# A change to a kernel

A Trainium2 kernel in Tile. Each change is traced through the code before it is run; then its result is given, and at the end why.

## The inputs

From the reference program:

~~~python
D_MODEL = 1024
BATCH = 1
SEQ = 256
DEPTH = 2
GRID_W = 64
CTX_LEN = 256
N_MIXERS = 2
N_EVEN = (DEPTH + 1) // 2
N_ODD = DEPTH // 2
CHUNK = 128
A_WIDTH = D_MODEL
A_GROUPS = 16
A_GROUP_CH = A_WIDTH // A_GROUPS
HEAD_DIM = 64
N_Q_HEADS = D_MODEL // HEAD_DIM
N_KV_HEADS = 4
Q_PER_KV = N_Q_HEADS // N_KV_HEADS
QKV_WIDTH = (N_Q_HEADS + 2 * N_KV_HEADS) * HEAD_DIM
WINDOW = 128
BLOCK = 128
ROPE_BASE = 10000.0
D_FF = (7 * D_MODEL) // 2
N_EXPERTS = 8
TOP_K = 2
EPS = 1e-6
NEG_INF = -1e30
kernel_name = 'hybrid_chunkmlp_swa_moe_dit'
_first_inputs = setup_inputs
_narrow_inputs = setup_inputs
~~~

The reference program's inputs, by name, type and shape:

~~~text
x: float32 [1, 256, 1024]
c: float32 [1, 1024]
ctx: float32 [1, 256, 1024]
c_ctx: float32 [1024]
ada_w: float32 [2, 1024, 6144]
ada_b: float32 [2, 6144]
norm_g: float32 [2, 2, 1024]
final_g: float32 [1024]
a_w_in: float32 [1, 1024, 2048]
a_v_g: float32 [1, 1024]
a_v_b: float32 [1, 1024]
a_w_s: float32 [1, 16, 128, 128]
a_b_s: float32 [1, 16, 128]
a_w_out: float32 [1, 1024, 1024]
b_w_qkv: float32 [1, 1024, 1536]
b_sink: float32 [1, 16]
b_w_out: float32 [1, 1024, 1024]
ffn_w_gate: float32 [1, 1024, 3584]
ffn_w_up: float32 [1, 1024, 3584]
ffn_w_down: float32 [1, 3584, 1024]
moe_w_router: float32 [1, 1024, 8]
moe_w_gate: float32 [1, 8, 1024, 3584]
moe_w_up: float32 [1, 8, 1024, 3584]
moe_w_down: float32 [1, 8, 3584, 1024]
~~~

## The kernel

This version passes the check below. Parts that the changes do not touch are left out, as marked.

~~~python
import numpy as np
import concourse.bass as bass
import concourse.tile as tile
from concourse import mybir
import concourse._compat as _compat
def _quiet(msg, *args, **kwargs):
    pass
_compat.warn_once_per_call_stack = _quiet
_compat.log.warn_once_per_call_stack = _quiet
F32 = mybir.dt.float32
F32R = mybir.dt.float32r
I32 = mybir.dt.int32
AF = mybir.ActivationFunctionType
OP = mybir.AluOpType
AX = mybir.AxisListType
PSUM = bass.MemoryType.PSUM
P = 128
D = 1024
DT = D // P
T = 512
HD = 64
NQ = 16
NKV = 4
DFF = 3584
FT = DFF // P
NE = 8
EPS = 1e-6
NEG = -1e30
GROUPS = 16
UNIT = 2048
NX = 3
CST = {}
def constants():
    i = np.arange(P)
    parts = []
    off = 0
    def add(name, a):
        nonlocal off
        a = np.asarray(a, np.float32).reshape(P, -1)
        CST[name] = (off, off + a.shape[1])
        off += a.shape[1]
        parts.append(a)
    add("ident", np.eye(P))
    add("before", i[:, None] < i[None, :])
    add("ones", np.ones((P, P)))
    add("iota", np.broadcast_to(i[None, :], (P, P)))
    add("mask0", np.where(i[None, :] <= i[:, None], 0.0, NEG))
    add("mask1", np.where(i[None, :] >= i[:, None], 0.0, NEG))
    e = np.arange(NE)
    add("lower", np.broadcast_to((e[None, :] < e[:, None]).reshape(1, -1), (P, NE * NE)))
    half = 16
    inv = (np.float32(10000.0) ** (-np.arange(half, dtype=np.float32) / np.float32(half))).astype(np.float32)
    cos = np.zeros((256, 64), np.float32)
    sin = np.zeros((256, 64), np.float32)
    for a, pos in ((0, np.arange(256) // 64), (1, np.arange(256) % 64)):
        ang = pos.astype(np.float32)[:, None] * inv[None, :]
        c, s = np.cos(ang), np.sin(ang)
        cos[:, 32 * a:32 * a + 16] = c
        cos[:, 32 * a + 16:32 * a + 32] = c
        sin[:, 32 * a:32 * a + 16] = -s
        sin[:, 32 * a + 16:32 * a + 32] = s
    add("cos", cos.reshape(2, P, 64).transpose(1, 0, 2))
    add("sin", sin.reshape(2, P, 64).transpose(1, 0, 2))
    return np.ascontiguousarray(np.concatenate(parts, axis=1))
CONST = constants()
def body(tc, nc, I, out, dbg=None):
    ctxs = []
    def pool(**kw):
        return tc.tile_pool(**kw)
    V, A, PE = nc.vector, nc.scalar, nc.tensor
    from contextlib import ExitStack
    top = ExitStack()
    with top:
        con = top.enter_context(pool(name="con", bufs=1))
        psp = top.enter_context(pool(name="psum", bufs=1, space=PSUM))
        wst = top.enter_context(pool(name="wst", bufs=3))
        hpool = tc.tile_pool(name="hpool", bufs=1, side="right")
        hp = hpool.__enter__()
        cur = {}
        class Phase:
            def __init__(self, name, hi, lo):
                self.p = pool(name=name, bufs=1, reuse_waits="tile")
                self.n = (hi, lo)
            def __enter__(self):
                cur["p"] = self.p.__enter__()
                cur["n"] = self.n
                return cur["p"]
            def __exit__(self, *a):
                return self.p.__exit__(*a)
        def s2(bufs):
            cur["s2"] = bufs
        def s2t(dt=F32):
            return cur["p"].tile([P, 512], dt, name="s2", bufs=cur["s2"])
        def mm_ps(dt=F32):
            return psp.tile([P, 512], dt, name="mm", bufs=6)
        def tp_ps(dt=F32):
            return psp.tile([P, 512], dt, name="tp", bufs=2)
        def split(hi, lo, src):
            A.copy(hi, src)
            V.tensor_sub(lo, src, hi)
        def load_unit(src, shape):
            cur["i"] = cur.get("i", 0) + 1 if "x" in cur else -7
            if cur["i"] >= 0 and cur["i"] % (3 + NX) < NX:
                t = cur["x"].tile([P, UNIT], F32, name="wst2")
            else:
                t = wst.tile([P, UNIT], F32, name="wst")
            v = t.rearrange("p (a b) -> p a b", b=shape[1])
            nc.sync.dma_start(v, src)
            return v
        def weights(src, shape):
            v = load_unit(src, shape)
            hi = cur["p"].tile([P, UNIT], F32R, name="whi", bufs=cur["n"][0]).rearrange("p (a b) -> p a b", b=shape[1])
            lo = cur["p"].tile([P, UNIT], F32R, name="wlo", bufs=cur["n"][1]).rearrange("p (a b) -> p a b", b=shape[1])
            split(hi, lo, v)
            return hi, lo
        class Stream:
            def __init__(self, units):
                self.units = list(units)
                self.ready = []
            def ahead(self, n):
                while self.units and len(self.ready) < n:
                    self.ready.append(weights(*self.units.pop(0)))
            def take(self, look=1):
                self.ahead(1)
                r = self.ready.pop(0)
                self.ahead(look)
                return r
        def by_rows(W, r0, k, c0, n):
            return W[r0:r0 + k * P, c0:c0 + n].rearrange("(k p) n -> p k n", p=P), (k, n)
        def mm3(ps, sh, sl, mh, ml, start, stop):
            PE.matmul(ps, sh, mh, start=start, stop=False)
            PE.matmul(ps, sh, ml, start=False, stop=False)
            PE.matmul(ps, sl, mh, start=False, stop=stop)
        phase = Phase("dense", 2, 2)
        ph = phase.__enter__()
        s2(8)
        NB = 6
        SLOT = 4096 + 64
        def slot(dt, pattern, **kw):
            t = ph.tile([P, SLOT], dt, name="b16", bufs=NB)
            return t[:, :4096].rearrange(pattern, **kw)
        cst = con.tile([P, CONST.shape[1]], F32, name="cst")
        xtok = {}
        cc = s2t()[0:32, :P]
        nc.sync.dma_start(cc[0:8, :], I["c"].rearrange("o (k p) -> (o k) p", p=P))
        nc.sync.dma_start(cc[8:16, :], I["c_ctx"].rearrange("(k p) -> k p", p=P))
        nc.sync.dma_start(cc[16:32, :], I["a_b_s"].rearrange("o g p -> (o g) p"))
        nc.sync.dma_start(cst, I["consts"])
        vec = s2t()[:, :P]
        nc.sync.dma_start(vec[0:96, :], I["ada_b"].rearrange("l (k p) -> (l k) p", p=P))
        nc.sync.dma_start(vec[96:128, :], I["norm_g"].rearrange("l n (k p) -> (l n k) p", p=P))
        sinkb = con.tile([P, NQ], F32, name="sinkb")
        nc.sync.dma_start(sinkb, I["b_sink"].to_broadcast([P, NQ]))
        def C(name):
            a, b = CST[name]
            return cst[:, a:b]
        ident = C("ident")
        ones = C("ones")
        epst = con.tile([P, 1], F32, name="epst")
        V.memset(epst, EPS)
        hT = hp.tile([P, DT, T], F32, name="hT")
        for i, n in enumerate(("x", "ctx")):
            u = load_unit(I[n][0].rearrange("(c p) d -> p c d", p=P), (2, D))
            for c in range(2):
                xtok[2 * i + c] = u[:, c, :]
        cs = s2t()[0:32, :P]
        A.activation(cs[0:16, :], cc[0:16, :], AF.Silu)
        cT32 = con.tile([P, DT, 32], F32, name="cT32")
        V.memset(cT32, 0.0)
        pt = tp_ps()
        PE.transpose(pt[:, 0:16], cs[0:16, :], ident[0:16, 0:16])
        V.tensor_copy(cT32[:, :, 0:2], pt[:, 0:16].rearrange("p (s k) -> p k s", s=2))
        pt = tp_ps()
        PE.transpose(pt[:, 0:P], vec, ident)
        vecT = con.tile([P, P], F32, name="vecT")
# ... lines 176 to 178 left out
        bsT = con.tile([P, 32], F32, name="bsT")
        pt = tp_ps()
        PE.transpose(pt[:, 0:32], cc, ident[0:32, 0:32])
        V.tensor_copy(bsT, pt[:, 0:32])
        for c in range(4):
            for h in range(2):
                pt = tp_ps()
                for d in range(4):
                    PE.transpose(pt[:, d * P:(d + 1) * P], xtok[c][:, (4 * h + d) * P:(4 * h + d + 1) * P], ident)
                src = pt.rearrange("p (d t) -> p d t", d=4)
                dst = hT[:, 4 * h:4 * h + 4, c * P:(c + 1) * P]
                if h:
                    A.copy(dst, src)
                else:
                    V.tensor_copy(dst, src)
        vv = slot(F32, "p (t c) -> p t c", t=4)
        rB0 = con.tile([P, T], F32, name="rb", bufs=1)
        r0 = con.tile([P, 3, 4], F32, name="r0")
        half = con.tile([P, 4], F32, name="half")
        V.memset(half, -0.5)
        def rpow(out_, in_):
            nc.gpsimd.tensor_tensor(out_, in_, half[:, :in_.shape[-1]], op=OP.pow)
        for i in range(2):
            for c in (2 * i, 2 * i + 1):
                A.activation(vv[:, c, :], xtok[c], AF.Square, accum_out=r0[:, 0, c:c + 1])
            cs_ = slice(2 * i, 2 * i + 2)
            V.tensor_scalar(r0[:, 1, cs_], r0[:, 0, cs_], 1.0 / D, EPS, op0=OP.mult, op1=OP.add)
            rpow(r0[:, 2, cs_], r0[:, 1, cs_])
            dg = s2t()
            for c in (0, 1):
                V.tensor_scalar(dg[:, c * P:(c + 1) * P], ident, r0[:, 2, 2 * i + c:2 * i + c + 1], None, op0=OP.mult)
            pr = mm_ps()
            PE.matmul(pr[:, :256], ones, dg[:, :256], start=True, stop=True)
            V.tensor_copy(rB0[:, 256 * i:256 * i + 256], pr[:, :256])
        identr = con.tile([P, P], F32R, name="identr")
        V.tensor_copy(identr, ident)
        maskr = con.tile([P, 2, P], F32R, name="maskr")
        V.tensor_copy(maskr[:, 0, :], C("mask0"))
        V.tensor_copy(maskr[:, 1, :], C("mask1"))
        modT = [con.tile([P, 48, 2], F32, name=f"modT{l}") for l in range(2)]
        G = [[con.tile([P, DT, 2], F32, name=f"G{l}{n}") for n in range(2)] for l in range(2)]
        g2row = con.tile([P, D], F32, name="g2row")
        def ada_first():
            sv = I["ada_w"][0].rearrange("(k p) (m d c) -> p k m d c", p=P, m=6, d=DT)
            for d in range(DT):
                t = wst.tile([P, UNIT], F32, name="wst")
# ... lines 225 to 244 left out
        def ada(l, cg):
            ps = mm_ps()
            for k in range(DT):
                u = load_unit(I["ada_w"][l, k * P:(k + 1) * P, cg * UNIT:(cg + 1) * UNIT].unsqueeze(1), (1, UNIT))
                for j in range(4):
                    PE.matmul(ps[32 * j:32 * j + 32, :], cT32[:, k, :], u[:, 0, 512 * j:512 * j + 512],
                              start=(k == 0), stop=(k == DT - 1))
                if k < DT - 1:
                    yield
            ev = s2t()
            V.tensor_copy(ev, ps)
            pt = tp_ps()
            for m in range(4):
                PE.transpose(pt[:, m * P:(m + 1) * P], ev[:, m * P:(m + 1) * P], ident)
            dst = modT[l][:, cg * 16:(cg + 1) * 16, :].rearrange("p (j m) s -> p m j s", j=4)
            src = pt.rearrange("p (m j s) -> p m j s", m=4, j=4)
            bias = adabT[:, l, cg * 16:(cg + 1) * 16].rearrange("p (j m) -> p m j", j=4)
            for s in range(2):
                V.tensor_add(dst[:, :, :, s], src[:, :, :, s], bias)
            n = {0: 0, 2: 1}.get(cg)
            if n is not None:
                sc = modT[l][:, (8, 32)[n]:(16, 40)[n], :]
                for s in range(2):
                    V.scalar_tensor_tensor(G[l][n][:, :, s], sc[:, :, s], 1.0, ngT[:, l, n, :], op0=OP.add, op1=OP.mult)
            if l == 1 and cg == 2:
                nc.sync.dma_start(g2row, I["ada_b"][1:2, 5 * D:6 * D].to_broadcast([P, D]))
                for j in (2, 3):
                    pb = mm_ps()
                    row = s2t()[:, :P]
                    V.memset(row, 0.0)
                    V.memset(row[32 * j:32 * j + 1, :], 1.0)
                    PE.matmul(pb, row, ev, start=True, stop=True)
                    V.tensor_add(g2row[:, (j - 2) * 512:(j - 1) * 512], pb, g2row[:, (j - 2) * 512:(j - 1) * 512])
            yield
        feeders = []
        def feed(n=1):
            while n > 0 and feeders:
                try:
                    next(feeders[0])
                    n -= 1
                except StopIteration:
                    feeders.pop(0)
        def mod(l, i, d, s):
            return modT[l][:, 8 * i + d, s:s + 1]
        nacc = con.tile([P, 2, 256], F32, name="nacc")
        HS = (slice(0, 256), slice(256, 512))
        def stat(d, h):
            if d == 0:
                A.activation(nacc[:, h, :], hT[:, 0, HS[h]], AF.Square)
                return
            sq = s2t()
            A.activation(sq[:, :256], hT[:, d, HS[h]], AF.Square)
            V.tensor_add(nacc[:, h, :], nacc[:, h, :], sq[:, :256])
        def rnorm(h):
            ps = mm_ps()
            for c in range(2):
                PE.matmul(ps[:, c:c + 1], nacc[:, h, c * P:(c + 1) * P], ones[:, 0:1], start=True, stop=True)
            r = con.tile([P, 2, 2], F32, name="rn", bufs=2)
            V.tensor_scalar(r[:, 0, :], ps[:, 0:2], 1.0 / D, EPS, op0=OP.mult, op1=OP.add)
            rpow(r[:, 1, :], r[:, 0, :])
            dg = s2t()
            for c in range(2):
                V.tensor_scalar(dg[:, c * P:(c + 1) * P], ident, r[:, 1, c:c + 1], None, op0=OP.mult)
            pr = mm_ps()
            PE.matmul(pr[:, :256], ones, dg[:, :256], start=True, stop=True)
            rb = rB0[:, HS[h]]
            V.tensor_copy(rb, pr[:, :256])
            return rb
        def modulated(l, n, d, h, rb, dst=None):
            tmp = s2t()
            V.tensor_mul(tmp[:, :256], hT[:, d, HS[h]], rb)
            hn = s2t()[:, :256] if dst is None else dst
            A.activation(hn, tmp[:, :256], AF.Identity, bias=mod(l, 3 * n, d, h), scale=G[l][n][:, d, h:h + 1])
            return hn
        def hn_tiles():
            return [slot(F32R, "p (d t) -> p d t", d=DT) for _ in range(2)]
        def norm_split(l, n, h, rb, hi, lo):
            for d in range(DT):
                split(hi[:, d, HS[h]], lo[:, d, HS[h]], modulated(l, n, d, h, rb))
        def residual(d, ps, l, i, h):
            V.scalar_tensor_tensor(hT[:, d, HS[h]], ps, mod(l, i, d, h), hT[:, d, HS[h]], op0=OP.mult, op1=OP.add)
        def project(hi, lo, toks, evict, before=None, nfeed=0, look=1):
            ps = {}
            for k in range(DT):
                if before is not None:
                    before(k)
                if k % 4 == 0:
                    wh, wl = stream.take(look)
                    feed(nfeed)
                for t in toks:
                    if k == 0:
                        ps[t] = mm_ps()
                    ts = slice(t * P, (t + 1) * P)
                    mm3(ps[t], hi[:, k, ts], lo[:, k, ts], wh[:, k % 4, :], wl[:, k % 4, :], k == 0, k == DT - 1)
            for t in toks:
                evict(t, ps[t])
        Win, Wo, Wq, Wp = I["a_w_in"][0], I["a_w_out"][0], I["b_w_qkv"][0], I["b_w_out"][0]
        Wg, Wu, Wd = I["ffn_w_gate"][0], I["ffn_w_up"][0], I["ffn_w_down"][0]
        plan = [by_rows(Win, 512 * kh, 4, c0, 512) for c0 in (1024, 1536, 0, 512) for kh in range(2)]
        plan += [by_rows(Wo, 0, 8, 256 * b, 256) for b in range(4)]
        for g in range(8):
            if g < 7:
                plan += [by_rows(W, 0, 8, 512 * g + 256 * fh, 256) for W in (Wg, Wu) for fh in range(2)]
            if g > 0:
                plan += [by_rows(Wd, 512 * (g - 1), 4, 512 * dg, 512) for dg in range(2)]
        plan += [by_rows(Wq, 512 * kh, 4, c0, 512) for c0 in (0, 1024, 512) for kh in range(2)]
        plan += [by_rows(Wp, 0, 8, 256 * b, 256) for b in range(4)]
        stream = Stream(plan)
        hn_hi, hn_lo = hn_tiles()
        vs_hi, vs_lo = (slot(F32R, "p (t c) -> p t c", t=4) for _ in range(2))
        ut = slot(F32, "p (t c) -> p t c", t=4)
        first = ada_first()
        def first_norm(d):
            next(first)
            tmp = s2t()
            V.tensor_mul(tmp, hT[:, d, :], rB0)
            hn = s2t()
            for h in range(2):
                A.activation(hn[:, HS[h]], tmp[:, HS[h]], AF.Identity, bias=mod(0, 0, d, h), scale=G[0][0][:, d, h:h + 1])
            split(hn_hi[:, d, :], hn_lo[:, d, :], hn)
        def gelu_v(h):
            def f(t, ps):
                A.activation(vv[:, t, 512 * h:512 * h + 512], ps, AF.Gelu_apprx_tanh)
            return f
        def gelu_u(h):
            def f(t, ps):
                A.activation(ut[:, t, 512 * h:512 * h + 512], ps, AF.Gelu_apprx_tanh)
            return f
        def startup(k):
            first_norm(k)
            if k == 3:
                stream.ahead(1)
        project(hn_hi, hn_lo, range(4), gelu_v(0), before=startup, look=0)
        feeders += [ada(0, 1), ada(0, 2)]
        project(hn_hi, hn_lo, range(4), gelu_v(1), nfeed=2)
        vgv = wst.tile([P, UNIT], F32, name="wst")
        vgb, vbb = vgv[:, 0:D], vgv[:, D:2 * D]
        nc.sync.dma_start(vgb, I["a_v_g"].to_broadcast([P, D]))
        nc.sync.dma_start(vbb, I["a_v_b"].to_broadcast([P, D]))
        mv = con.tile([P, 4, 4], F32, name="bmv")
        for t in range(4):
            stt = con.tile([P, 2, 6], F32, name="bst", bufs=2)
            for h in range(2):
                V.bn_stats(stt[:, h, :], vv[:, t, 512 * h:512 * h + 512])
            V.bn_aggr(mv[:, t, 0:2], stt)
            V.tensor_scalar(mv[:, t, 2:3], mv[:, t, 1:2], EPS, None, op0=OP.add)
            rpow(mv[:, t, 3:4], mv[:, t, 2:3])
        for t in range(4):
            V.tensor_scalar(vv[:, t, :], vv[:, t, :], mv[:, t, 0:1], mv[:, t, 3:4], op0=OP.subtract, op1=OP.mult)
            V.tensor_mul(vv[:, t, :], vv[:, t, :], vgb)
            V.tensor_add(vv[:, t, :], vv[:, t, :], vbb)
            split(vs_hi[:, t, :], vs_lo[:, t, :], vv[:, t, :])
        project(hn_hi, hn_lo, range(4), gelu_u(0), nfeed=2)
        wsT = slot(F32R, "p (i g q) -> p i g q", i=2, g=GROUPS)
        wsT_hi, wsT_lo = wsT[:, 0], wsT[:, 1]
        wsu = load_unit(I["a_w_s"][0].rearrange("g p q -> p g q"), (GROUPS, P))
        for b in range(4):
            pt = tp_ps()
            for g in range(4):
                PE.transpose(pt[:, g * P:(g + 1) * P], wsu[:, 4 * b + g, :], ident)
            split(wsT_hi[:, 4 * b:4 * b + 4, :], wsT_lo[:, 4 * b:4 * b + 4, :], pt.rearrange("p (g q) -> p g q", g=4))
        def spatial(d):
            ps = mm_ps().rearrange("p (g n c) -> p g n c", g=2, n=4)
            for g2 in range(2):
                g = 2 * d + g2
                cs_ = slice(64 * g, 64 * g + 64)
                mm3(ps[:, g2], wsT_hi[:, g, :], wsT_lo[:, g, :], vs_hi[:, :, cs_], vs_lo[:, :, cs_], True, True)
            for g2 in range(2):
                g = 2 * d + g2
                u = ut[:, :, 64 * g:64 * g + 64]
                V.scalar_tensor_tensor(u, ps[:, g2], bsT[:, 16 + g:17 + g], u, op0=OP.add, op1=OP.mult)
        def gated(d):
            pt = tp_ps()
            for n in range(4):
                PE.transpose(pt[:, n * P:(n + 1) * P], ut[:, n, P * d:P * d + P], ident)
            split(us_hi[:, d, :], us_lo[:, d, :], pt)
        for d in range(4):
            spatial(d)
        project(hn_hi, hn_lo, range(4), gelu_u(1), nfeed=2)
        us_hi, us_lo = hn_tiles()
        for d in range(4):
            gated(d)
        for d in range(4, 8):
            spatial(d)
        for d in range(4, 8):
            gated(d)
        def out_proj(a, l, i, both, after, nfeed=0):
            full = slice(0, T) if both else HS[0]
            hs = (0, 1) if both else (0,)
            def mm(ps, u, d, k, sl):
                ds_ = slice((d % 2) * P, (d % 2) * P + P)
                ah, al = a(k, sl)
                mm3(ps[:, sl], u[0][:, k, ds_], u[1][:, k, ds_], ah, al, k == 0, k == DT - 1)
            def done(ps, d, h):
                residual(d, ps[:, HS[h]], l, i, h)
                stat(d, h)
            u = []
            for i_ in range(2):
                u.append(stream.take())
                feed(nfeed)
            ps = [mm_ps() for _ in range(4)]
            for k in range(DT):
                for d in range(4):
                    mm(ps[d], u[d // 2], d, k, full)
            for d in range(4):
                for h in hs:
                    done(ps[d], d, h)
            u = stream.take()
            feed(nfeed)
            for d in (4, 5):
                ps = mm_ps()
                for k in range(DT):
                    mm(ps, u, d, k, full)
                for h in hs:
                    done(ps, d, h)
            u = stream.take()
            feed(nfeed)
            ps = [mm_ps() for _ in range(2)]
            for h in hs:
                for d in (6, 7):
                    for k in range(DT):
                        mm(ps[d - 6], u, d, k, HS[h])
                    done(ps[d - 6], d, h)
                if h == 0:
                    after()
        class Norm:
            def __init__(self, l, n):
                self.l, self.n = l, n
            def half(self, h):
                if h == 0:
                    self.t = hn_tiles()
                norm_split(self.l, self.n, h, rnorm(h), *self.t)
        norm = Norm(0, 1)
        out_proj(lambda k, sl: (us_hi[:, k, sl], us_lo[:, k, sl]), 0, 2, True, lambda: norm.half(0), nfeed=1)
        hn_hi, hn_lo = norm.t
        def ffn_down(a, after):
# ... lines 481 to 497 left out
        for g in range(7):
            a = slot(F32R, "p (i f t) -> p i f t", i=2, f=4)
            sg = {}
            def gate_up_mm(ps, u, f, k, sl):
                fs = slice(f * P, f * P + P)
                mm3(ps[:, sl], u[0][:, k, fs], u[1][:, k, fs], hn_hi[:, k, sl], hn_lo[:, k, sl], k == 0, k == DT - 1)
            def evict(which, f, ps):
                if which == "g":
                    sg[f] = s2t()
                    A.activation(sg[f], ps, AF.Silu)
                else:
                    V.tensor_mul(sg[f], sg[f], ps)
                    split(a[:, 0, f, :], a[:, 1, f, :], sg[f])
            for which in ("g", "u"):
                if g == 0 and which == "g":
                    u = []
                    ps = []
                    for h in range(2):
                        for fh in range(2):
                            if h == 0:
                                u.append(stream.take())
                                ps += [mm_ps() for _ in range(2)]
                            for k in range(DT):
                                for f2 in range(2):
                                    gate_up_mm(ps[2 * fh + f2], u[fh], f2, k, HS[h])
                            if h == 0 and fh == 0:
                                norm.half(1)
                            if h == 1:
                                for f2 in range(2):
                                    evict(which, 2 * fh + f2, ps[2 * fh + f2])
                    continue
                for fh in range(2):
                    u = stream.take()
                    feed(1)
                    for f2 in range(2):
                        ps = mm_ps()
                        for k in range(DT):
                            gate_up_mm(ps, u, f2, k, slice(0, T))
                        evict(which, 2 * fh + f2, ps)
            if prev is not None:
                ffn_down(prev, None)
            prev = a
        feed(100)
        norm = Norm(1, 0)
        ffn_down(prev, lambda: norm.half(0))
        hn_hi, hn_lo = norm.t
        kT = slot(F32R, "p (i h t) -> p i h t", i=2, h=NKV)
        vflat = ph.tile([P, SLOT], F32R, name="b16", bufs=NB)
        vp = vflat[:, :4096].rearrange("p (i t c) -> p i t c", i=2, t=4)
        nc.gpsimd.memset(vflat.bitcast(F32), 0.0)
        qTs = slot(F32R, "p (h t) -> p h t", h=NQ)
        qT = [qTs[:, 4 * i:4 * i + 4, :] for i in range(NKV)]
        def rope(ps, c, nh):
            w = nh * 64
            t1 = s2t()
            t2 = s2t()
            co = C("cos")[:, c * 64:c * 64 + 64]
            si = C("sin")[:, c * 64:c * 64 + 64]
            V.tensor_mul(t1[:, :w].rearrange("p (h e) -> p h e", e=64), ps[:, :w].rearrange("p (h e) -> p h e", e=64),
                         co.unsqueeze(1).to_broadcast([P, nh, 64]))
            sv = si.rearrange("p (a b e) -> p a b e", a=2, b=2)
            pv = ps[:, :w].rearrange("p (h a b e) -> p h a b e", a=2, b=2, e=16)
            tv = t2[:, :w].rearrange("p (h a b e) -> p h a b e", a=2, b=2, e=16)
            for b in range(2):
                for a in range(2):
                    V.tensor_mul(tv[:, :, a, b, :], pv[:, :, a, 1 - b, :],
                                 sv[:, a, b, :].unsqueeze(1).to_broadcast([P, nh, 16]))
            V.tensor_add(t1[:, :w], t1[:, :w], t2[:, :w])
            return t1[:, :w]
        def kv_evict(t, ps):
            k = rope(ps, t, NKV) if t < 2 else ps[:, 0:256]
            kk = k.rearrange("p (h e) -> p h e", e=64)
            ks = [s2t(F32R).rearrange("p (h a e) -> p h a e", h=NKV, a=2) for _ in range(2)]
            A.copy(ks[0][:, :, 0, :], kk)
            A.copy(ks[0][:, :, 1, :], kk)
            for i in range(2):
                V.tensor_sub(ks[1][:, :, i, :], kk, ks[0][:, :, 0, :])
            for i in range(2):
                pt = tp_ps(F32R)
                for h in range(NKV):
                    PE.transpose(pt[:, h * P:h * P + P], ks[i][:, h, :, :].rearrange("p a e -> p (a e)"), identr)
                src = pt.bitcast(F32).rearrange("p (h t) -> p h t", h=NKV)
                if i:
                    V.tensor_copy(kT[:, i, :, t * P:(t + 1) * P], src)
                else:
                    A.copy(kT[:, i, :, t * P:(t + 1) * P], src)
            v = ps[:, 256:512].rearrange("p (h e) -> p h e", e=64)
            vd = [vp[:, i, t, :].rearrange("p (h b e) -> p h b e", h=NKV, b=2)[:, :, 1, :] for i in range(2)]
            split(vd[0], vd[1], v)
        def q_evict(half):
            def f(t, ps):
                q = rope(ps, t, 8).rearrange("p (h e) -> p h e", e=64)
                for b in range(2):
                    qs = s2t(F32R).rearrange("p (h a e) -> p h a e", h=4, a=2)
                    qb = q[:, 4 * b:4 * b + 4, :]
                    A.copy(qs[:, :, 0, :], qb)
                    V.tensor_sub(qs[:, :, 1, :], qb, qs[:, :, 0, :])
                    pt = tp_ps(F32R)
                    for h in range(4):
                        PE.transpose(pt[:, h * P:h * P + P], qs[:, h, :, :].rearrange("p a e -> p (a e)"), identr)
                    A.copy(qT[2 * half + b][:, :, t * P:(t + 1) * P], pt.bitcast(F32).rearrange("p (h t) -> p h t", h=4))
            return f
        def scores(kvh, qc):
            mx = con.tile([P, 6, 4], F32, name="mx", bufs=3)
            sc = {}
            for h4 in range(4):
                ps = mm_ps()
                sc[h4] = ps
                q = qT[kvh][:, h4, qc * P:(qc + 1) * P]
                PE.matmul(ps, q, kT[:, 0, kvh, :], start=True, stop=False)
                PE.matmul(ps, q, kT[:, 1, kvh, :], start=False, stop=False)
                ks_ = slice((1 - qc) * P, (2 - qc) * P)
                PE.matmul(ps[:, ks_], identr, maskr[:, qc, :], start=False, stop=True)
                V.tensor_reduce(mx[:, 0, h4:h4 + 1], ps, axis=AX.X, op=OP.max)
            sk = sinkb[:, 4 * kvh:4 * kvh + 4]
            V.scalar_tensor_tensor(mx[:, 1, :], mx[:, 0, :], 0.125, sk, op0=OP.mult, op1=OP.max)
            V.tensor_scalar(mx[:, 2, :], mx[:, 1, :], -1.0, None, op0=OP.mult)
            V.tensor_sub(mx[:, 3, :], sk, mx[:, 1, :])
            pp = {}
            for h4 in range(4):
                pp[h4] = s2t()
                A.activation(pp[h4], sc[h4], AF.Exp, bias=mx[:, 2, h4:h4 + 1], scale=0.125,
                             accum_out=mx[:, 4, h4:h4 + 1])
            A.activation(mx[:, 3, :], mx[:, 3, :], AF.Exp)
            V.tensor_add(mx[:, 4, :], mx[:, 4, :], mx[:, 3, :])
            V.reciprocal(mx[:, 5, :], mx[:, 4, :])
            for h4 in range(4):
                V.tensor_scalar(pp[h4], pp[h4], mx[:, 5, h4:h4 + 1], None, op0=OP.mult)
            return pp
        def transposed(pp):
            pT = slot(F32R, "p (i k a b q) -> p i k a b q", i=2, k=4, a=2, b=2)
            for h4 in range(4):
                pt = tp_ps()
                for kc in range(4):
                    PE.transpose(pt[:, kc * P:kc * P + P], pp[h4][:, kc * P:kc * P + P], ident)
                pr, par = divmod(h4, 2)
                split(pT[:, 0, :, par, pr, :], pT[:, 1, :, par, pr, :], pt.rearrange("p (k q) -> p k q", k=4))
            return pT
        def values(kvh, qc, pT):
            ps = mm_ps()
            n = 0
            for kc in range(4):
                for par in range(2):
                    vst = [vflat[:, 2048 * i + 512 * kc + 128 * kvh + 64 * (1 - par):][:, :P] for i in range(2)]
                    mv_ = [pT[:, i, kc, par].rearrange("p a b -> p (a b)") for i in range(2)]
                    mm3(ps[:, :256], vst[0], vst[1], mv_[0], mv_[1], n == 0, n == 7)
                    n += 1
            qs_ = slice(qc * P, (qc + 1) * P)
            split(oT[:, 0, 2 * kvh:2 * kvh + 2, qs_], oT[:, 1, 2 * kvh:2 * kvh + 2, qs_],
                  ps[:, :256].rearrange("p (a t) -> p a t", a=2))
        def second_half(k):
            if k == 4:
                norm.half(1)
        project(hn_hi, hn_lo, range(2), q_evict(0), before=second_half)
        project(hn_hi, hn_lo, range(4), kv_evict)
        batches = [(kvh, qc) for kvh in range(NKV) for qc in range(2)]
        pp = {0: scores(*batches[0])}
        oT = slot(F32R, "p (i d t) -> p i d t", i=2, d=DT)
        pT = {}
        for b in range(9):
            if b == 3:
                project(hn_hi, hn_lo, range(2), q_evict(1))
            if b < 7:
                pp[b + 1] = scores(*batches[b + 1])
            if b < 8:
                pT[b] = transposed(pp.pop(b))
            if b > 0:
                values(*batches[b - 1], pT.pop(b - 1))
        rb = {}
        def after():
            rb[0] = rnorm(0)
# ... lines 669 to 672 left out
        ph = phase.__enter__()
        s2(3)
        wr = con.tile([P, DT, NE], F32, name="wr")
        nc.sync.dma_start(wr, I["moe_w_router"][0].rearrange("(k p) e -> p k e", p=P))
        xT = ph.tile([P, DT, 256], F32, name="xg", bufs=2)
        lgp = mm_ps()
        for d in range(DT):
            modulated(1, 1, d, 0, rb, xT[:, d, :])
            PE.matmul(lgp[0:NE, :256], wr[:, d, :], xT[:, d, :], start=(d == 0), stop=(d == DT - 1))
        lgT = s2t()
        V.tensor_copy(lgT[0:NE, :256], lgp[0:NE, :256])
        lgt = mm_ps()
        for c in range(2):
            PE.transpose(lgt[:, NE * c:NE * c + NE], lgT[0:NE, c * P:(c + 1) * P], ident[0:NE, 0:NE])
        lg = con.tile([P, 2, NE], F32, name="lg")
        V.tensor_copy(lg, lgt[:, 0:16].rearrange("p (c e) -> p c e", c=2))
        rank = con.tile([P, 2, NE], F32, name="rank")
        sel = con.tile([P, 2, NE], F32, name="sel")
        gates = con.tile([P, 2, NE], F32, name="gates")
        pos = con.tile([P, 2, NE], F32, name="pos")
        low = C("lower").rearrange("p (a b) -> p a b", a=NE)
        rs = con.tile([P, 2, 4], F32, name="rs")
        for c in range(2):
# ... lines 696 to 698 left out
            ta = con.tile([P, NE, NE], F32, name="rta", bufs=1)
            tb = con.tile([P, NE, NE], F32, name="rtb", bufs=1)
# ... lines 701 to 703 left out
            V.tensor_add(ta, ta, tb)
            V.tensor_reduce(rank[:, c, :], ta, axis=AX.X, op=OP.add)
            V.tensor_scalar(sel[:, c, :], rank[:, c, :], 1.5, None, op0=OP.is_lt)
            V.tensor_reduce(rs[:, c, 0:1], l, axis=AX.X, op=OP.max, negate=True)
            A.activation(gates[:, c, :], l, AF.Exp, bias=rs[:, c, 0:1], scale=1.0)
            V.tensor_mul(gates[:, c, :], gates[:, c, :], sel[:, c, :])
            V.tensor_reduce(rs[:, c, 1:2], gates[:, c, :], axis=AX.X, op=OP.add)
            V.reciprocal(rs[:, c, 2:3], rs[:, c, 1:2])
            V.tensor_scalar(gates[:, c, :], gates[:, c, :], rs[:, c, 2:3], None, op0=OP.mult)
        pp_ = mm_ps()
        PE.matmul(pp_[:, 0:8], C("before"), sel[:, 0, :], start=True, stop=True)
        PE.matmul(pp_[:, 8:16], C("before"), sel[:, 1, :], start=True, stop=False)
# ... lines 716 to 719 left out
        most = con.tile([P, 1], F32, name="most")
        V.tensor_reduce(most, pp_[:, 16:24], axis=AX.X, op=OP.max)
        mosti = con.tile([P, 1], I32, name="mosti")
        V.tensor_copy(mosti, most)
        xt = ph.tile([P, 2, 2, D], F32R, name="xt", bufs=1)
        acct = ph.tile([P, 2, D], F32, name="acc", bufs=1)
        def acc(c, h):
            return acct[:, c, 512 * h:512 * h + 512]
# ... lines 728 to 735 left out
        def gather(e0, base):
            r = Pair()
            oh = ph.tile([P, 2, 2, P], F32R, name="oh", bufs=2)
            io = C("iota")
            for c in range(2):
                p_ = pos[:, c, e0:e0 + 2]
                if base:
                    pb = con.tile([P, 2], F32, name="posb", bufs=4)
# ... lines 744 to 748 left out
            r.xg = ph.tile([P, 2, DT, 256], F32R, name="xg", bufs=2)
# ... lines 750 to 757 left out
            r.oht = ph.tile([P, 2, 256], F32R, name="oht", bufs=2)
# ... lines 759 to 763 left out
            r.gs = con.tile([P, 2], F32, name="gs", bufs=2)
# ... lines 765 to 781 left out
        NCH = DFF // 512
        Mg, Mu, Md = I["moe_w_gate"][0], I["moe_w_up"][0], I["moe_w_down"][0]
        def expert_units():
            for i in range(NE * NCH + 1):
                e, j = divmod(i, NCH)
                if i < NE * NCH:
                    for kh in range(2):
                        yield by_rows(Mg[e], 512 * kh, 4, 512 * j, 512)
                    for kh in range(2):
                        yield by_rows(Mu[e], 512 * kh, 4, 512 * j, 512)
                if i > 0:
                    e, j = divmod(i - 1, NCH)
                    for f2 in range(2):
                        yield by_rows(Md[e], 512 * j + 256 * f2, 2, 0, D)
        def gate_up(e, r, ps):
            for kh in range(2):
                wh, wl = stream.take()
                for k4 in range(4):
                    k = 4 * kh + k4
                    es = slice((e % 2) * P, (e % 2) * P + P)
                    mm3(ps, r.xg[:, 0, k, es], r.xg[:, 1, k, es], wh[:, k4, :], wl[:, k4, :], k == 0, k == DT - 1)
        def act_t(a):
            pt = tp_ps()
            for f in range(4):
                PE.transpose(pt[:, f * P:f * P + P], a[:, f * P:f * P + P], ident)
            at = ph.tile([P, 2, 4, P], F32R, name="at", bufs=2)
            split(at[:, 0], at[:, 1], pt.rearrange("p (f s) -> p f s", f=4))
            return at
        def down(e, j, at, ya):
            for i in range(2):
                wh, wl = stream.take()
                for f2 in range(2):
                    f = 2 * i + f2
                    for h in range(2):
                        hs = slice(512 * h, 512 * h + 512)
                        mm3(ya[h], at[:, 0, f, :], at[:, 1, f, :], wh[:, f2, hs], wl[:, f2, hs],
                            j == 0 and f == 0, j == NCH - 1 and f == 3)
        def combine(e, r, ya):
            for h in range(2):
                hs = slice(512 * h, 512 * h + 512)
                yh = ph.tile([P, 2, 512], F32R, name="yh", bufs=2)
                y = s2t()
                V.scalar_tensor_tensor(y, ya[h], r.gs[:, e % 2:e % 2 + 1], g2row[:, hs], op0=OP.mult, op1=OP.mult)
                split(yh[:, 0], yh[:, 1], y)
                for c in range(2):
                    ps = tp_ps()
                    for i in range(2):
                        PE.matmul(ps, r.oht[:, e % 2, c * P:(c + 1) * P], yh[:, i], start=(i == 0), stop=(i == 1))
                    V.tensor_add(acc(c, h), acc(c, h), ps)
        def experts(base):
# ... lines 832 to 834 left out
            for e in range(NE):
# ... lines 836 to 838 left out
                for j in range(NCH):
                    pg = mm_ps()
                    gate_up(e, r, pg)
                    a = ph.tile([P, 512], F32, name="sg", bufs=3)
# ... lines 843 to 861 left out
        fgb = wst.tile([P, UNIT], F32, name="wst")[:, 0:D]
        nc.sync.dma_start(fgb, I["final_g"].rearrange("(o n) -> o n", o=1).to_broadcast([P, D]))
        fs = con.tile([P, 2, 4], F32, name="fs")
        jk = wst.tile([P, UNIT], F32, name="wst")
        o = wst.tile([P, UNIT], F32, name="wst")
# ... lines 867 to 876 left out
_INS = ["x", "c", "ctx", "c_ctx", "ada_w", "ada_b", "norm_g", "final_g", "a_w_in", "a_v_g", "a_v_b", "a_w_s", "a_b_s",
        "a_w_out", "b_w_qkv", "b_sink", "b_w_out", "ffn_w_gate", "ffn_w_up", "ffn_w_down", "moe_w_router", "moe_w_gate",
        "moe_w_up", "moe_w_down"]
def kernel(**inputs):
# ... lines 881 to 885 left out
    I = {n: nc.dram_tensor(f"in_{n}_dram", arrays[f"in_{n}_dram"].shape, F32, kind="ExternalInput").ap()
         for n in _INS + ["consts"]}
    out = nc.dram_tensor("out_0_dram", (1, 256, D), F32, kind="ExternalOutput").ap()
# ... lines 889 to 893 left out
~~~

## The check

Each version is built for the chip and then run in the instruction-level simulator with its race detector on. The run must end, and the outputs must be finite and agree with the reference within bounds. A version can fail by a data race, a semaphore race, a deadlock, NaN or inf, wrong values, a read of memory that it has not written, or a refusal by the build. The simulator fills memory that was never written with NaN and refuses most reads of bytes that still belong to an earlier tile. Tile gives a tile its slot at its first write; tiles of one tag take their slots in the order in which the code first writes them, while other ready work may be reordered; a deadlock over slots is found when the kernel is built.

## Change 1, to the kernel above

~~~diff
--- before.py
+++ after.py
@@ -29,6 +29,10 @@
 GROUPS = 16
 UNIT = 2048
 NX = 3
+QAT = (0, 2, 4)
+SCACT = (1, 3)
+TMM = ()
+S2 = 9
 CST = {}
 def constants():
     i = np.arange(P)
@@ -133,7 +137,7 @@
             PE.matmul(ps, sl, mh, start=False, stop=stop)
         phase = Phase("dense", 2, 2)
         ph = phase.__enter__()
-        s2(8)
+        s2(S2)
         NB = 6
         SLOT = 4096 + 64
         def slot(dt, pattern, **kw):
@@ -323,21 +327,49 @@
                 split(hi[:, d, HS[h]], lo[:, d, HS[h]], modulated(l, n, d, h, rb))
         def residual(d, ps, l, i, h):
             V.scalar_tensor_tensor(hT[:, d, HS[h]], ps, mod(l, i, d, h), hT[:, d, HS[h]], op0=OP.mult, op1=OP.add)
-        def project(hi, lo, toks, evict, before=None, nfeed=0, look=1):
+        def project(hi, lo, evict, before=None, nfeed=0, look=1):
             ps = {}
-            for k in range(DT):
+            def mm(t, k):
+                if k == 0:
+                    ps[t] = mm_ps()
+                ts = slice(t * P, (t + 1) * P)
+                mm3(ps[t], hi[:, k, ts], lo[:, k, ts], wh[:, k % 4, :], wl[:, k % 4, :], k == 0, k == DT - 1)
+                if k == DT - 1:
+                    evict(t, ps[t])
+            for kh in range(2):
                 if before is not None:
-                    before(k)
-                if k % 4 == 0:
-                    wh, wl = stream.take(look)
-                    feed(nfeed)
+                    for k in range(4 * kh, 4 * kh + 4):
+                        before(k)
+                        if k % 4 == 0:
+                            wh, wl = stream.take(look)
+                        for t in range(4):
+                            mm(t, k)
+                    continue
+                wh, wl = stream.take(look)
+                feed(nfeed)
+                for t in range(4):
+                    for k in range(4 * kh, 4 * kh + 4):
+                        mm(t, k)
+        def project_heads(hi, lo, toks, evict, after_k=None):
+            u = stream.take()
+            ps = {}
+            def mm(t, k):
+                if k == 0:
+                    ps[t] = mm_ps()
+                ts = slice(t * P, (t + 1) * P)
+                mm3(ps[t][:, :256], hi[:, k, ts], lo[:, k, ts], u[0][:, k, :], u[1][:, k, :], k == 0, k == DT - 1)
+            if after_k is not None:
+                for k in range(DT):
+                    for t in toks:
+                        mm(t, k)
+                    after_k(k)
                 for t in toks:
-                    if k == 0:
-                        ps[t] = mm_ps()
-                    ts = slice(t * P, (t + 1) * P)
-                    mm3(ps[t], hi[:, k, ts], lo[:, k, ts], wh[:, k % 4, :], wl[:, k % 4, :], k == 0, k == DT - 1)
-            for t in toks:
-                evict(t, ps[t])
+                    evict(t, ps[t])
+            else:
+                for t in toks:
+                    for k in range(DT):
+                        mm(t, k)
+                    evict(t, ps[t])
         Win, Wo, Wq, Wp = I["a_w_in"][0], I["a_w_out"][0], I["b_w_qkv"][0], I["b_w_out"][0]
         Wg, Wu, Wd = I["ffn_w_gate"][0], I["ffn_w_up"][0], I["ffn_w_down"][0]
         plan = [by_rows(Win, 512 * kh, 4, c0, 512) for c0 in (1024, 1536, 0, 512) for kh in range(2)]
@@ -347,7 +379,7 @@
                 plan += [by_rows(W, 0, 8, 512 * g + 256 * fh, 256) for W in (Wg, Wu) for fh in range(2)]
             if g > 0:
                 plan += [by_rows(Wd, 512 * (g - 1), 4, 512 * dg, 512) for dg in range(2)]
-        plan += [by_rows(Wq, 512 * kh, 4, c0, 512) for c0 in (0, 1024, 512) for kh in range(2)]
+        plan += [by_rows(Wq, 0, 8, c0, 256) for c0 in (0, 1024, 1280, 256, 512, 768)]
         plan += [by_rows(Wp, 0, 8, 256 * b, 256) for b in range(4)]
         stream = Stream(plan)
         hn_hi, hn_lo = hn_tiles()
@@ -374,9 +406,9 @@
             first_norm(k)
             if k == 3:
                 stream.ahead(1)
-        project(hn_hi, hn_lo, range(4), gelu_v(0), before=startup, look=0)
+        project(hn_hi, hn_lo, gelu_v(0), before=startup, look=0)
         feeders += [ada(0, 1), ada(0, 2)]
-        project(hn_hi, hn_lo, range(4), gelu_v(1), nfeed=2)
+        project(hn_hi, hn_lo, gelu_v(1), nfeed=2)
         vgv = wst.tile([P, UNIT], F32, name="wst")
         vgb, vbb = vgv[:, 0:D], vgv[:, D:2 * D]
         nc.sync.dma_start(vgb, I["a_v_g"].to_broadcast([P, D]))
@@ -394,7 +426,7 @@
             V.tensor_mul(vv[:, t, :], vv[:, t, :], vgb)
             V.tensor_add(vv[:, t, :], vv[:, t, :], vbb)
             split(vs_hi[:, t, :], vs_lo[:, t, :], vv[:, t, :])
-        project(hn_hi, hn_lo, range(4), gelu_u(0), nfeed=2)
+        project(hn_hi, hn_lo, gelu_u(0), nfeed=2)
         wsT = slot(F32R, "p (i g q) -> p i g q", i=2, g=GROUPS)
         wsT_hi, wsT_lo = wsT[:, 0], wsT[:, 1]
         wsu = load_unit(I["a_w_s"][0].rearrange("g p q -> p g q"), (GROUPS, P))
@@ -420,7 +452,7 @@
             split(us_hi[:, d, :], us_lo[:, d, :], pt)
         for d in range(4):
             spatial(d)
-        project(hn_hi, hn_lo, range(4), gelu_u(1), nfeed=2)
+        project(hn_hi, hn_lo, gelu_u(1), nfeed=2)
         us_hi, us_lo = hn_tiles()
         for d in range(4):
             gated(d)
@@ -564,7 +596,7 @@
                                  sv[:, a, b, :].unsqueeze(1).to_broadcast([P, nh, 16]))
             V.tensor_add(t1[:, :w], t1[:, :w], t2[:, :w])
             return t1[:, :w]
-        def kv_evict(t, ps):
+        def k_evict(t, ps):
             k = rope(ps, t, NKV) if t < 2 else ps[:, 0:256]
             kk = k.rearrange("p (h e) -> p h e", e=64)
             ks = [s2t(F32R).rearrange("p (h a e) -> p h a e", h=NKV, a=2) for _ in range(2)]
@@ -581,21 +613,20 @@
                     V.tensor_copy(kT[:, i, :, t * P:(t + 1) * P], src)
                 else:
                     A.copy(kT[:, i, :, t * P:(t + 1) * P], src)
-            v = ps[:, 256:512].rearrange("p (h e) -> p h e", e=64)
+        def v_evict(t, ps):
+            v = ps[:, :256].rearrange("p (h e) -> p h e", e=64)
             vd = [vp[:, i, t, :].rearrange("p (h b e) -> p h b e", h=NKV, b=2)[:, :, 1, :] for i in range(2)]
             split(vd[0], vd[1], v)
-        def q_evict(half):
+        def q_evict(kvh):
             def f(t, ps):
-                q = rope(ps, t, 8).rearrange("p (h e) -> p h e", e=64)
-                for b in range(2):
-                    qs = s2t(F32R).rearrange("p (h a e) -> p h a e", h=4, a=2)
-                    qb = q[:, 4 * b:4 * b + 4, :]
-                    A.copy(qs[:, :, 0, :], qb)
-                    V.tensor_sub(qs[:, :, 1, :], qb, qs[:, :, 0, :])
-                    pt = tp_ps(F32R)
-                    for h in range(4):
-                        PE.transpose(pt[:, h * P:h * P + P], qs[:, h, :, :].rearrange("p a e -> p (a e)"), identr)
-                    A.copy(qT[2 * half + b][:, :, t * P:(t + 1) * P], pt.bitcast(F32).rearrange("p (h t) -> p h t", h=4))
+                q = rope(ps, t, 4).rearrange("p (h e) -> p h e", e=64)
+                qs = s2t(F32R).rearrange("p (h a e) -> p h a e", h=4, a=2)
+                A.copy(qs[:, :, 0, :], q)
+                V.tensor_sub(qs[:, :, 1, :], q, qs[:, :, 0, :])
+                pt = tp_ps(F32R)
+                for h in range(4):
+                    PE.transpose(pt[:, h * P:h * P + P], qs[:, h, :, :].rearrange("p a e -> p (a e)"), identr)
+                A.copy(qT[kvh][:, :, t * P:(t + 1) * P], pt.bitcast(F32).rearrange("p (h t) -> p h t", h=4))
             return f
         def scores(kvh, qc):
             mx = con.tile([P, 6, 4], F32, name="mx", bufs=3)
@@ -622,12 +653,15 @@
             V.tensor_add(mx[:, 4, :], mx[:, 4, :], mx[:, 3, :])
             V.reciprocal(mx[:, 5, :], mx[:, 4, :])
             for h4 in range(4):
-                V.tensor_scalar(pp[h4], pp[h4], mx[:, 5, h4:h4 + 1], None, op0=OP.mult)
+                if h4 in SCACT:
+                    A.activation(pp[h4], pp[h4], AF.Copy, scale=mx[:, 5, h4:h4 + 1])
+                else:
+                    V.tensor_scalar(pp[h4], pp[h4], mx[:, 5, h4:h4 + 1], None, op0=OP.mult)
             return pp
         def transposed(pp):
             pT = slot(F32R, "p (i k a b q) -> p i k a b q", i=2, k=4, a=2, b=2)
             for h4 in range(4):
-                pt = tp_ps()
+                pt = mm_ps() if h4 in TMM else tp_ps()
                 for kc in range(4):
                     PE.transpose(pt[:, kc * P:kc * P + P], pp[h4][:, kc * P:kc * P + P], ident)
                 pr, par = divmod(h4, 2)
@@ -646,17 +680,19 @@
             split(oT[:, 0, 2 * kvh:2 * kvh + 2, qs_], oT[:, 1, 2 * kvh:2 * kvh + 2, qs_],
                   ps[:, :256].rearrange("p (a t) -> p a t", a=2))
         def second_half(k):
-            if k == 4:
+            if k == 5:
                 norm.half(1)
-        project(hn_hi, hn_lo, range(2), q_evict(0), before=second_half)
-        project(hn_hi, hn_lo, range(4), kv_evict)
+        project_heads(hn_hi, hn_lo, range(2), q_evict(0), second_half)
+        project_heads(hn_hi, hn_lo, range(4), k_evict)
+        project_heads(hn_hi, hn_lo, range(4), v_evict)
         batches = [(kvh, qc) for kvh in range(NKV) for qc in range(2)]
         pp = {0: scores(*batches[0])}
         oT = slot(F32R, "p (i d t) -> p i d t", i=2, d=DT)
         pT = {}
         for b in range(9):
-            if b == 3:
-                project(hn_hi, hn_lo, range(2), q_evict(1))
+            if b in QAT:
+                i = QAT.index(b) + 1
+                project_heads(hn_hi, hn_lo, range(2), q_evict(i))
             if b < 7:
                 pp[b + 1] = scores(*batches[b + 1])
             if b < 8:
~~~

### Trace

1. Hunks in order.
- Constants: `QAT`, `SCACT`, `TMM`, `S2` are added.
- `s2(S2)`: tag `s2` in pool "dense" goes from 8 to 9 slots of [128, 512] fp32.
- `project` loses `toks`, evicts inside `mm`, reorders the t/k loops; `project_heads` is new (tags `mm`, `whi`, `wlo`).
- `plan`: six `Wq` units of shape (8, 256) replace six of shape (4, 512).
- Four `project` calls drop `range(4)`.
- `kv_evict` splits into `k_evict` and `v_evict`; `q_evict` handles four heads (tags `s2`, `tp`; `kT`, `vp`, `qT`).
- `scores`: heads 1 and 3 are scaled by `A.activation(..., AF.Copy, scale=mx[:, 5, h4:h4 + 1])`.
- `transposed`: `TMM` is empty, so `pt` stays `tp_ps()`.
- Driver: `norm.half(1)` moves to after k == 5; q projections run at b = 0, 2, 4 (tag `b16`, `NB = 6`).

2. SBUF. One more `s2` slot is 512 × 4 = 2048 bytes per partition. Printed totals: `b16` 6 × 16640 = 99840; `whi` and `wlo` 4 × 8192 = 32768; `s2` 9 × 2048 = 18432; `wst` 3 × 8192 = 24576; `hT` 16384. These sum to 192000. In `con`: `cst` 1088 × 4 = 4352, `g2row` 4096, `rb` 2048, `nacc` 2048, `cT32` 1024, `maskr` 1024, `modT` 768, `identr` 512, `vecT` 512, other small tiles about 2000, so about 18400. The total is near 210400, against about 208 KiB = 212992 given in the Trainium skill, "SBUF — State Buffer". Allocations in left-out lines and padding cannot be added, so a margin of about 2.5 KiB is all the printed lines show.

3. `project` with `before`. k = 0: `before(0)`, `take(0)`, four `mm_ps()`; k = 4: second `take`; k = 7: `evict` per token. `mm` reads `wh`, `wl` through the closure after they are bound. `feed(nfeed)` is dropped there, but that call has `nfeed=0`. The order of `startup` and `take` equals the old one. The body of `ada_first` is left out.

4. `project` without `before`. kh = 0: t = 0 runs k = 0..3 with `start` at k = 0, then t = 1, 2, 3, each in its own `mm` tile; kh = 1 runs k = 4..7 and evicts. Peak `mm` tiles: four `ps[t]`, one open `ada` accumulator, and none further, as `ada(0, 2)` has l = 0 and skips `pb`. Five fit in six slots. The number of `feed` calls is two per project, as before. `take(1)` writes unit n+1 into the `whi` slot of unit n−1, whose matmuls are all earlier in the code.

5. Plan against use. Takes run q0, k, v, q1, q2, q3; columns are 0, 1024, 1280, 256, 512, 768. Q covers 0..1023, K 1024..1279, V 1280..1535. Each unit is 8 × 256 = 2048 = `UNIT`, and `u[0][:, k, :]` is [128, 256] against `ps[t][:, :256]`. Six takes meet six units, so the `Wp` units remain aligned.

6. Evictions read only written PSUM columns: `rope(ps, t, 4)` has w = 256, `k_evict` reads `ps[:, 0:256]`, `v_evict` reads `ps[:, :256]`. The q projection uses tokens 0 and 1, slices 0..255, written by `norm.half(0)`; `ffn_down` is left out. `norm.half(1)` writes columns 256..511 at k = 5, ahead of `project_heads(..., range(4), k_evict)`, which reads them at t = 2, 3. `scores(*batches[b + 1])` needs kvh = 1 at b = 1, kvh = 2 at b = 3, kvh = 3 at b = 5; q1, q2, q3 are written at b = 0, 2, 4. Every read has an earlier writer.

7. Activation `Copy` with a pointer `scale`, SBUF in and out, fp32. The Trainium skill, "ScalarE: Activation LUTs", states that scale may be a [128, 1] per-partition operand. `mx[:, 5, :]` is written by `V.reciprocal` just above. Whether the builder restricts `Copy` further, the Trainium skill does not say; no fault follows from the printed lines.

8. `s2` slots in the loop. At b = 0 `pp[0]` holds four tiles. The q evict for t = 0 takes `t1`, `t2`, `qs`, and again three for t = 1; each is released by its own evict. Then `scores` for `pp[1]` needs four more while `pp[0]` is still held: eight live of nine. At b = 2: `pp[2]` four, evict at most three per token, then `pp[3]` four. The ninth slot covers it.

9. `b16` slots. Does extending the life of `hn_hi`, `hn_lo` exceed six? Live tiles on entering the loop: `hn_hi`, `hn_lo`, `kT`, `vflat`, `qTs`, five in all. `kT`, `vflat` and `qTs` are read until the last batches. `oT` gets its slot at its first write, the `split` in `values`, at b = 1. Each `transposed` takes one `pT`.

10. The passing code, as a control. Its last read of `hn_*` is `project` at b == 3. b = 0: `pT[0]` is first written, six live. b = 1: `transposed` writes `pT[1]` before `values` reads `pT[0]` in code, a seventh tile of the tag. A slot comes from `pT[0]` only when `values(0)` has read it: the reads of `pT[0]` are the matmuls into `ps`, which need no `b16` slot and may be reordered ahead. So `pT[1]` takes that slot. Next in write order is `oT`: holders are `hn_hi`, `hn_lo`, `kT`, `vflat`, `qTs`, `pT[1]`. `pT[1]` is released by the matmuls of `values(1)` at b = 2, which need only an `mm` slot; `oT` could take that slot. Then `pT[2]` needs one, and only `hn_*` can free it. The old `project` at b == 3 depends on weights, two `mm` slots and `s2` tiles: written before it are `pp[2]`, `pp[3]`, eight of eight slots while `pT[2]` is blocked, but `hn_*` is released by the matmuls alone, not by the evict. Those need `mm` tiles in write order after `scores(3)` and `values(1)`; both are free to run, since `oT` exists. The matmuls run, `hn_*` frees two slots, and the passing code closes.

11. The new code. `hn_*` is last read by the q3 matmuls at b = 4. Up to `oT` the sequence is as in step 10: after it the holders are `hn_hi`, `hn_lo`, `kT`, `vflat`, `qTs`, `oT`, six of six. `pT[2]` (b = 2) needs a slot; only the q3 matmuls can free one. Their `ps[t] = mm_ps()` tiles are first written in code order within tag `mm`, after these: b = 2: q2 tiles, `scores(3)`, `values(1)`; b = 3: `scores(4)`, then `values(*batches[2], pT.pop(2))`, whose `ps = mm_ps()` is first written by `mm3(ps[:, :256], vst[0], vst[1], mv_[0], mv_[1], ...)` reading `pT[2]`. So the q3 `ps` comes after the `values(2)` `ps`, which needs `pT[2]`, which needs a slot held by `hn_*` until q3 has run. In the old code the project at b == 3 stood before `values(2)`; here it stands after. The cycle is closed on every schedule.

12. A second edge confirms it: `scores(4)` at b = 3 needs four `s2` tiles while `pp[2]` and `pp[3]` hold eight of nine, and its four `sc` tiles stay in `mm`; `pp[2]` is released only by `transposed`, whose `split` needs `pT[2]`.

13. Weighing. The slot cycle of step 11 follows from the write order per tag and is certain; it should be reported when the kernel is built. The SBUF margin of step 2 and the `Copy` operand of step 7 could bring a refusal earlier, but neither is shown by the printed lines. The forecast is a deadlock over tag `b16`, `pT[2]` against the q3 projection at b = 4.

Verdict before the run: it deadlocks (chance of passing: 10 in 100).

### Result

The version deadlocked.

~~~text
DeadlockException: Deadlock detected!
Tile whi_6256 (needed by I-6258, InstTensorCopy from kernel.py::103) is waiting for a slot of tag 'whi' (without tag= or offset=, a tile's tag is its name) of pool 'dense' (bufs=2); all of that tag's slots are held by whi_5518, whi_5798.
Tile tp_5660 (needed by I-5661, InstMatmult from kernel.py::666) is waiting for a slot of tag 'tp' (without tag= or offset=, a tile's tag is its name) of pool 'psum' (bufs=2); all of that tag's slots are held by tp_5646, tp_5653.
Tile wst_6741 (needed by I-6742, InstDMACopy from kernel.py::112) is waiting for a slot of tag 'wst' (without tag= or offset=, a tile's tag is its name) of pool 'wst' (bufs=3); all of that tag's slots are held by wst_6254, wst_6260, wst_6380.
Tile b16_5645 (needed by I-5651, InstTensorCopy from kernel.py::103) is waiting for a slot of tag 'b16' (without tag= or offset=, a tile's tag is its name) of pool 'dense' (bufs=6); all of that tag's slots are held by b16_4631, b16_4632, b16_4761, b16_4762, b16_4764, b16_5262.
Tile s2_5731 (needed by I-5732, InstActivation from kernel.py::650) is waiting for a slot of tag 's2' (without tag= or offset=, a tile's tag is its name) of pool 'dense' (bufs=9); all of that tag's slots are held by s2_5449, s2_5451, s2_5630, s2_5632, s2_5634, s2_5636, s2_5725, s2_5727, s2_5729.
If the tiles on a line above must be live at the same time, raise bufs= for their tag or give some of them another tag.
  line 925, in kernel: with tile.TileContext(nc) as tc:
~~~

## Trying a fix

Step 11 found this: `b16_5645` is `pT[2]`, and its six listed holders are `hn_hi`, `hn_lo`, `kT`, `vflat`, `qTs` and `oT`; `4` in `QAT` sets it off. The last q matmuls must stand before `pT[2]` in the code.

~~~diff
--- before.py
+++ after.py
@@ -30,5 +30,5 @@
 UNIT = 2048
 NX = 3
-QAT = (0, 2, 4)
+QAT = (0, 1, 2)
 SCACT = (1, 3)
 TMM = ()
~~~

The q3 matmuls now precede `pT[2]` and `values(2)`. They need two `mm` tiles beside the one `values(0)` may hold, and free two `b16` slots, for `oT` and `pT[2]`. At b = 2, `pp[1]` and `pp[2]` may leave one `s2` slot, but `transposed` for batch 1 needs only the `values(0)` matmuls to proceed. Each q tile is still written before its scores. The thin SBUF margin remains the main risk; a pass is likely. Chance of passing: 87 in 100.

The patched version passed the check.

The pass bears out that an earlier q3 projection removes the cycle, and shows that `S2 = 9` and the scaled `Copy` are accepted; it was not run on a chip. The patch cures the fault for the check, moving the q2 projection from b = 2 to b = 1 and the q3 projection from b = 4 to b = 2. "must stand before `pT[2]`" is false: the earlier project at `b == 3` stood after it, ahead of `values(2)`. `(0, 2, 3)` was not run.

## Why change 1 failed

The rule is Tile's: tiles of one tag are first written in code order. So a matmul that frees a `b16` slot must not have its `mm` tile queued behind one whose matmul needs that slot. In the earlier kernel the last `project`, at `b == 3`, stood before the `values` call for batch 2, and that place protected these lines.

On a chip. The build stops while the instructions are being ordered, so no program exists and nothing reaches a chip.

The trace in hindsight. Step 11 decided it. Step 12 is false in "`pp[2]` and `pp[3]` hold eight of nine": the transposes of heads 0 and 1 ran into the two `tp` tiles and freed two, so 2 + 4 = 6, and `scores(4)` took three slots and waits for the fourth. Its "four `sc` tiles stay in `mm`" is false too: three of the `Exp` activations ran, so only the last `sc` tile is still to be read. Nor is the `s2` wait a second edge of the cycle: it follows from the blocked `pT[2]`, and the q3 matmuls need no `s2` tile. Step 10 makes the same slip in "eight of eight slots while `pT[2]` is blocked", since the transposes of two heads of `pp[2]` need no `b16` slot; its conclusion stands. Steps 2, 3 and 6 rested on left-out lines. The patched version keeps `S2 = 9` and the `Copy` with a pointer `scale` and passes, which settles the doubts of steps 2 and 7 for the check.

To carry over. When a change moves the last reader of long-lived tiles into a pipelined loop, or to a later trip of it, count the holders of that tag at each trip, and check that no tile which the releasing instruction writes is first written, in code order, after a tile of the same tag whose first write needs the blocked slot.
